# Finer waits between the Q and V projections, the first score block and the first pool-branch projection, with removal of unused semaphores

A Trainium2 kernel in raw Bass, reviewed for correctness before it was run.

## The reference

~~~python
import jax, jax.numpy as jnp
from jax import lax
import numpy as np
D_MODEL = 1024
BATCH = 1
SEQ = 512
DEPTH = 1
DEC_BATCH = 1
DEC_SEQ = 64
PAST_LEN = 1024
CHUNK = 64
N_META = 16
POOL_W = D_MODEL // 2
POOL_WINDOWS = (2, 4, 8, 16)
N_POOL_GROUPS = len(POOL_WINDOWS)
POOL_GC = POOL_W // N_POOL_GROUPS
POOL_STATE = max(POOL_WINDOWS) - 1
SB_HEADS = 8
SB_HEAD_DIM = 64
ATTN_W = SB_HEADS * SB_HEAD_DIM
QBLOCK = 128
D_FF = 4 * D_MODEL
IN_W = POOL_W + 3 * ATTN_W + 2 * D_MODEL
LN_EPS = 1e-5
ALPHA = (2.0 * DEPTH) ** 0.25
BETA_INIT = (8.0 * DEPTH) ** -0.25
SB_SCALE = SB_HEAD_DIM ** -0.5
kernel_name = "hybrid_pool_stickbreak_streaming_step"
def _layer_norm(x, g, b):
    xf = x.astype(jnp.float32)
    mu = jnp.mean(xf, axis=-1, keepdims=True)
    var = jnp.mean(jnp.square(xf - mu), axis=-1, keepdims=True)
    return ((xf - mu) * lax.rsqrt(var + LN_EPS) * g + b).astype(x.dtype)
def _multiscale_pool(u, u_past, n_past):
    B, T, C = u.shape
    full = jnp.concatenate([u_past, u], axis=1)
    csum = jnp.concatenate([jnp.zeros((B, 1, C), jnp.float32),
                            jnp.cumsum(full.astype(jnp.float32), axis=1)], axis=1)
    hi = csum[:, POOL_STATE + 1:]
    pos = jnp.arange(T)
    outs = []
    for g, w in enumerate(POOL_WINDOWS):
        sl = slice(g * POOL_GC, (g + 1) * POOL_GC)
        lo = csum[:, POOL_STATE + 1 - w: POOL_STATE + 1 - w + T, sl]
        cnt = jnp.minimum(w, n_past + pos + 1).astype(jnp.float32)[None, :, None]
        outs.append((hi[..., sl] - lo) / cnt)
    mean = jnp.concatenate(outs, axis=-1)
    pooled = (mean - u.astype(jnp.float32)).astype(u.dtype)
    return pooled, full[:, -POOL_STATE:]
def _sb_block(q_blk, q_idx, keys, vals):
    z = jnp.einsum('bqhd,bkhd->bhqk', q_blk, keys).astype(jnp.float32) * SB_SCALE
    visible = jnp.arange(keys.shape[1])[None, :] < q_idx[:, None]
    log_keep = jnp.where(visible, jax.nn.log_sigmoid(-z), 0.0)
    tail = lax.cumsum(log_keep, axis=3, reverse=True) - log_keep
    weight = jnp.where(visible, jnp.exp(jax.nn.log_sigmoid(z) + tail), 0.0)
    return jnp.einsum('bhqk,bkhd->bqhd', weight.astype(vals.dtype), vals)
def _stick_breaking_attention(q, keys, vals, n_hist):
    B, T, H, Dh = q.shape
    nblk = -(-T // QBLOCK)
    t_pad = nblk * QBLOCK
    q_pad = jnp.pad(q, ((0, 0), (0, t_pad - T), (0, 0), (0, 0)))
    q_blocks = q_pad.reshape(B, nblk, QBLOCK, H, Dh).transpose(1, 0, 2, 3, 4)
    idx_blocks = (n_hist + jnp.arange(t_pad)).reshape(nblk, QBLOCK)
    out = lax.map(lambda a: _sb_block(a[0], a[1], keys, vals), (q_blocks, idx_blocks))
    return out.transpose(1, 0, 2, 3, 4).reshape(B, t_pad, H, Dh)[:, :T]
def _layer(h, k_hist, v_hist, u_past, n_past, w_in, b_in, w_pool_grp, pool_scale, w_br_pool, w_br_attn,
           w_out, b_out, ln1_g, ln1_b, w_mlp1, b_mlp1, w_mlp2, b_mlp2, ln2_g, ln2_b):
    B, T, _ = h.shape
    z = h @ w_in + b_in
    u, q, k, v, ga, gb = jnp.split(
        z, [POOL_W, POOL_W + ATTN_W, POOL_W + 2 * ATTN_W, POOL_W + 3 * ATTN_W,
            POOL_W + 3 * ATTN_W + D_MODEL], axis=-1)
    pooled, u_state = _multiscale_pool(u, u_past, n_past)
    pooled = pooled.reshape(B, T, N_POOL_GROUPS, POOL_GC)
    pool_out = jnp.einsum('btgc,gcd->btgd', pooled, w_pool_grp).reshape(B, T, POOL_W) * pool_scale
    q = q.reshape(B, T, SB_HEADS, SB_HEAD_DIM)
    k = k.reshape(B, T, SB_HEADS, SB_HEAD_DIM)
    v = v.reshape(B, T, SB_HEADS, SB_HEAD_DIM)
    keys = jnp.concatenate([k_hist, k], axis=1)
    vals = jnp.concatenate([v_hist, v], axis=1)
    attn = _stick_breaking_attention(q, keys, vals, k_hist.shape[1]).reshape(B, T, ATTN_W)
    mix = jax.nn.sigmoid(ga) * (pool_out @ w_br_pool) + jax.nn.sigmoid(gb) * (attn @ w_br_attn)
    h = _layer_norm(ALPHA * h + (mix @ w_out + b_out), ln1_g, ln1_b)
    f = jnp.square(jax.nn.relu(h @ w_mlp1 + b_mlp1)) @ w_mlp2 + b_mlp2
    h = _layer_norm(ALPHA * h + f, ln2_g, ln2_b)
    return h, k, v, u_state
def setup_inputs(seed: int = 0) -> dict:
    key = jax.random.key(seed)
    ks = jax.random.split(key, 24)
    def nrm(k, shape, scale):
        return jax.random.normal(k, shape, jnp.float32) * scale
    return {
        "x_prompt": nrm(ks[0], (BATCH, SEQ, D_MODEL), 1.0),
        "x_sample": nrm(ks[1], (DEC_BATCH, DEC_SEQ, D_MODEL), 1.0),
        "cache_k": nrm(ks[2], (DEPTH, DEC_BATCH, PAST_LEN, SB_HEADS, SB_HEAD_DIM), 1.0),
        "cache_v": nrm(ks[3], (DEPTH, DEC_BATCH, PAST_LEN, SB_HEADS, SB_HEAD_DIM), 1.0),
        "state_pool": nrm(ks[4], (DEPTH, DEC_BATCH, POOL_STATE, POOL_W), 1.0),
        "meta": nrm(ks[5], (N_META, D_MODEL), 1.0),
        "ln_in_g": 1.0 + nrm(ks[6], (D_MODEL,), 0.05),
        "ln_in_b": nrm(ks[7], (D_MODEL,), 0.02),
        "w_in": nrm(ks[8], (DEPTH, D_MODEL, IN_W), D_MODEL ** -0.5),
        "b_in": nrm(ks[9], (DEPTH, IN_W), 0.02),
        "w_pool_grp": nrm(ks[10], (DEPTH, N_POOL_GROUPS, POOL_GC, POOL_GC), POOL_GC ** -0.5),
        "pool_scale": 1.0 + nrm(ks[11], (DEPTH, POOL_W), 0.1),
        "w_br_pool": nrm(ks[12], (DEPTH, POOL_W, D_MODEL), POOL_W ** -0.5 * BETA_INIT),
        "w_br_attn": nrm(ks[13], (DEPTH, ATTN_W, D_MODEL), ATTN_W ** -0.5 * BETA_INIT),
        "w_out": nrm(ks[14], (DEPTH, D_MODEL, D_MODEL), D_MODEL ** -0.5 * BETA_INIT),
        "b_out": nrm(ks[15], (DEPTH, D_MODEL), 0.02),
        "ln1_g": 1.0 + nrm(ks[16], (DEPTH, D_MODEL), 0.05),
        "ln1_b": nrm(ks[17], (DEPTH, D_MODEL), 0.02),
        "w_mlp1": nrm(ks[18], (DEPTH, D_MODEL, D_FF), D_MODEL ** -0.5 * BETA_INIT),
        "b_mlp1": nrm(ks[19], (DEPTH, D_FF), 0.02),
        "w_mlp2": nrm(ks[20], (DEPTH, D_FF, D_MODEL), D_FF ** -0.5 * BETA_INIT),
        "b_mlp2": nrm(ks[21], (DEPTH, D_MODEL), 0.02),
        "ln2_g": 1.0 + nrm(ks[22], (DEPTH, D_MODEL), 0.05),
        "ln2_b": nrm(ks[23], (DEPTH, D_MODEL), 0.02),
    }
def reference(x_prompt, x_sample, cache_k, cache_v, state_pool, meta, ln_in_g, ln_in_b, w_in, b_in,
              w_pool_grp, pool_scale, w_br_pool, w_br_attn, w_out, b_out, ln1_g, ln1_b,
              w_mlp1, b_mlp1, w_mlp2, b_mlp2, ln2_g, ln2_b):
    B = x_prompt.shape[0]
    meta_rows = jnp.broadcast_to(meta.astype(x_prompt.dtype)[None], (B, N_META, D_MODEL))
    hp = _layer_norm(jnp.concatenate([meta_rows, x_prompt], axis=1), ln_in_g, ln_in_b)
    hs = _layer_norm(x_sample, ln_in_g, ln_in_b)
    kp_l, vp_l, up_l, ks_l, vs_l, us_l = [], [], [], [], [], []
    for l in range(DEPTH):
        wl = (w_in[l], b_in[l], w_pool_grp[l], pool_scale[l], w_br_pool[l], w_br_attn[l], w_out[l], b_out[l],
              ln1_g[l], ln1_b[l], w_mlp1[l], b_mlp1[l], w_mlp2[l], b_mlp2[l], ln2_g[l], ln2_b[l])
        zero_hist = jnp.zeros((B, 0, SB_HEADS, SB_HEAD_DIM), hp.dtype)
        zero_pool = jnp.zeros((B, POOL_STATE, POOL_W), hp.dtype)
        hp, kp, vp, up = _layer(hp, zero_hist, zero_hist, zero_pool, 0, *wl)
        hs, ks_, vs_, us = _layer(hs, cache_k[l], cache_v[l], state_pool[l], POOL_STATE, *wl)
        kp_l.append(kp); vp_l.append(vp); up_l.append(up)
        ks_l.append(ks_); vs_l.append(vs_); us_l.append(us)
    y_prompt = hp[:, N_META:]
    return (y_prompt, hs, jnp.stack(kp_l), jnp.stack(vp_l), jnp.stack(up_l),
            jnp.stack(ks_l), jnp.stack(vs_l), jnp.stack(us_l))
_drawn_inputs = setup_inputs
def setup_inputs(seed=0):
    import zlib
    import numpy as np
    out = dict(_drawn_inputs(seed))
    spreads = {}
    factors = {'cache_k': 8.0,
     'cache_v': 3.957,
     'state_pool': 4.142,
     'ln_in_b': 2.737,
     'pool_scale': 3.919,
     'b_out': 3.435,
     'ln1_b': 2.84,
     'b_mlp1': 6.828,
     'b_mlp2': 3.356,
     'ln2_b': 2.912}
    for name, (base, spread) in spreads.items():
        noise = np.random.default_rng([zlib.crc32(name.encode()), seed]).standard_normal(out[name].shape)
        drawn = base * np.exp(spread * noise) if base else spread * noise
        out[name] = __import__('jax').numpy.asarray(drawn.astype(out[name].dtype))
    for name, factor in factors.items():
        out[name] = (out[name] * factor).astype(out[name].dtype)
    return out
~~~

## The kernel before

This version passed the check below.

Parts that the change does not touch are left out, as marked.

~~~python
from contextlib import ExitStack
import concourse.bass as bass
from concourse import mybir
F32 = mybir.dt.float32
F32R = mybir.dt.float32r
BF16 = mybir.dt.bfloat16
ALU = mybir.AluOpType
ACT = mybir.ActivationFunctionType
P = 128
D_MODEL, META, SEQ, DEC, PAST = 1024, 16, 512, 64, 1024
HEADS, HD = 8, 64
ATTN_W, POOL_W, D_FF = HEADS * HD, 512, 4096
POOL_WINDOWS = (2, 4, 8, 16)
STATE = max(POOL_WINDOWS) - 1
T = META + SEQ + DEC
TA = SEQ + DEC
HT, HA = T // 2, TA // 2
KC = D_MODEL // P
PAIRS = HEADS // 2
ALPHA = 2.0 ** 0.25
SB_SCALE = HD ** -0.5
LN_EPS = 1e-5
NEG = -1.0e30
BANK = 512
EXP_AND_LN, SIGMOIDS = 6, 2
UNIT = KC * P
U_K, U_Q, U_V, U_U, U_GATE, U_BR, U_OUT = 0, 4, 8, 12, 16, 32, 40
U_MLP1, U_MLP2 = (48, 80), (64, 96)
UNITS = 112
RAW, SPLIT = 4, 2
N_K, N_Q, N_U, N_GATE, N_BR, N_OUT = 0, 4, 8, 12, 28, 36
N_MLP1, N_MLP2 = (44, 68), (60, 84)
FH = D_FF // P // 2
V_BIN, V_PSCALE, V_BOUT = 0, 32, 36
V_LNIN_G, V_LNIN_B, V_LN1_G, V_LN1_B, V_LN2_G, V_LN2_B = 44, 52, 60, 68, 76, 84
V_B1, V_B2, V_COUNT = 92, 124, 132
C_U, C_Q, C_K, C_GATE = 0, 4, 8, 16
QS = [max(0, P * b - META) for b in range(5)]
QW = [SEQ - q for q in QS]
OFF = [sum(QW[:b]) for b in range(5)]
ZP = sum(QW)
ZS = 3 * BANK
SLOTS = 4
TAIL = T - P
SAMPLE_BLOCKS = [(8, 7, 6), (5, 4, 3), (2, 1, 0)]
ITEMS = 3 + HEADS
def pieces(i):
    return [(p * BANK, (p + 1) * BANK) for p in range(3)] if i < 3 else [(OFF[2], ZP), (0, OFF[2])]
def split_at(i, p):
    return (3 * i + p) % SLOTS * BANK if i < 3 else pieces(i)[p][0]
def pieces_before(i):
    return sum(len(pieces(j)) for j in range(i))
def adds(i, p):
    return 2 if i >= 3 or (i and p == 0) else 1 if p else 0
def adds_upto(i, p):
    return sum(adds(j, q) for j in range(i + 1) for q in range(len(pieces(j))) if (j, q) <= (i, p))
_halves = [(u, h) for u in range(U_U, U_BR) for h in range(2)]
BEFORE = [_halves[4 * i - 2:4 * i + 1] for i in range(1, ITEMS - 1)]
BEFORE = [[]] + BEFORE + [_halves[-2:]]
AFTER = [_halves[:2]] + [_halves[4 * i + 1:4 * i + 2] for i in range(1, ITEMS - 1)] + [[]]
LAG = 4
SHIFT_AFTER = ((), (), (0,), (1, 2), (3, 4), (5,))
UP = META + SEQ
UT = UP + STATE + DEC
def bank_pieces(dst, n):
    at = 0
    while at < n:
        w = min(n - at, BANK - (dst + at) % BANK)
        yield dst + at, at, w
        at += w
def encoder_step(nc, x, wstream, vecs_d, bv_d, kc_d, vc_d, state_d, wpool_d, y_out, k_out, v_out, s_out):
    with ExitStack() as ctx:
        base = 16512
        def sb(name, shape, dt, at):
            return nc.alloc_sbuf_tensor_at(name, [P] + shape, dt, offset=base + 4 * at)
        def sem(name):
            return ctx.enter_context(nc.semaphore(name))
        raw = sb("raw", [RAW, UNIT], F32, 0)
        whi = sb("whi", [SPLIT, UNIT], F32R, 4096)
        wlo = sb("wlo", [SPLIT, UNIT], F32R, 6144)
        h_hi = sb("h_hi", [KC, T], F32R, 8192)
        h_lo = sb("h_lo", [KC, T], F32R, 12928)
        bv = sb("bv", [ATTN_W], F32, 17664)
        tri = sb("tri", [P], F32, 18176)
        below = sb("below", [P], F32, 18304)
        tri_r = sb("tri_r", [P], F32R, 18432)
        below_r = sb("below_r", [P], F32R, 18560)
        ident = sb("ident", [P], BF16, 18688)
        mask_diag = sb("mask_diag", [P], BF16, 18752)
        mask_tail = sb("mask_tail", [META], BF16, 18816)
        mask_new = sb("mask_new", [HEADS, DEC], BF16, 18824)
        vecs = sb("vecs", [V_COUNT], F32, 19080)
        bq8 = sb("bq8", [4], F32, 19216)
        b1_now = sb("b1_now", [4], F32, 19224)
        wpool = sb("wpool", [4, P], F32, 19232)
        A0 = 19744
        kcache = sb("kcache", [PAIRS, PAST], F32, A0)
        vcache = sb("vcache", [8, ATTN_W], F32, A0 + 4096)
        gates = sb("gates", [2, KC, TA], F32, A0)
        k_t = sb("k_t", [PAIRS, T], F32, A0 + 9216)
        q_t = sb("q_t", [HEADS, TA], F32, A0 + 11584)
        v_t = sb("v_t", [5, ATTN_W], F32, A0 + 16192)
        attn_hi = sb("attn_hi", [PAIRS, TA], F32R, A0 + 18752)
        attn_lo = sb("attn_lo", [PAIRS, TA], F32R, A0 + 21056)
        u_t = sb("u_t", [4, UT], F32, A0 + 23360)
        sa = sb("sa", [ZS], F32, A0 + 25848)
# ... lines 107 to 121 left out
        z = ctx.enter_context(nc.psum_tensor("z", [P, 3, BANK], F32))
        xo = ctx.enter_context(nc.psum_tensor("xo", [P, 2, BANK], F32))
        lin = ctx.enter_context(nc.psum_tensor("lin", [P, 2, BANK], F32))
        small = ctx.enter_context(nc.psum_tensor("small", [P, BANK], F32))
        zf = z[:, :, :].rearrange("p b n -> p (b n)")
        vecs_in, bv_in, wpool_in = sem("vecs_in"), sem("bv_in"), sem("wpool_in")
        kc_in, vc_in, state_in = sem("kc_in"), sem("vc_in"), sem("state_in")
        x_in = [[sem(f"x_in{h}_{k}") for k in range(KC // 2)] for h in range(2)]
        unit_in = [sem(f"unit_in{s}") for s in range(RAW)]
        hi_split, lo_split = sem("hi_split"), sem("lo_split")
        half_done, unit_done = sem("half_done"), sem("unit_done")
        bank_free = [sem("bank_free0"), sem("bank_free1")]
        made, consts = sem("made"), sem("consts")
        q_zero, bq8_done = sem("q_zero"), sem("bq8_done")
        v_ready, k_stored, v_stored, s_stored, y_stored = (
            sem("v_ready"), sem("k_stored"), sem("v_stored"), sem("s_stored"), sem("y_stored"))
        qk_done, abs_done, expn_done, ln_done, sp_done = (
            sem("qk_done"), sem("abs_done"), sem("expn_done"), sem("ln_done"), sem("sp_done"))
        sphi_done, splo_done, run_done, tri_done, w_done, pv_done = (
            sem("sphi_done"), sem("splo_done"), sem("run_done"), sem("tri_done"), sem("w_done"), sem("pv_done"))
        attn_hi_done, attn_lo_done = sem("attn_hi_done"), sem("attn_lo_done")
        win_done, ust_done, pooled = sem("win_done"), sem("ust_done"), sem("pooled")
        pool_mm, pool_scaled, pool_hi_done, pool_lo_done = (
            sem("pool_mm"), sem("pool_scaled"), sem("pool_hi_done"), sem("pool_lo_done"))
        sig_done, br_gated, br_summed, mix_hi_done, mix_lo_done = (
            sem("sig_done"), sem("br_gated"), sem("br_summed"), sem("mix_hi_done"), sem("mix_lo_done"))
        prepared = sem("prepared")
        shift1_done = sem("shift1_done")
        hi_added = sem("hi_added")
        pair_added, pair_sq_added = sem("pair_added"), sem("pair_sq_added")
        b1_loaded, ln2_added = sem("b1_loaded"), sem("ln2_added")
        relu_done, f_hi_done, f_sq_done, f_lo_done = (
            sem("relu_done"), sem("f_hi_done"), sem("f_sq_done"), sem("f_lo_done"))
        class Norm:
            def __init__(self, name, width, r_at, tmp_at, g, b, col, direct, by_dve, sq_slots=2):
                self.w, self.hw, self.g, self.b, self.col = width, width // 2, g, b, col
                self.direct, self.by_dve = direct, by_dve
                self.r = sb(name + "_r", [KC, width], F32, A0 + r_at)
                t = [sb(f"{name}_{s}", [n, width], F32, A0 + tmp_at + o * width)
                     for s, n, o in (("shift", 1, 0), ("sum", 1, 1), ("sumsq", 1, 2), ("mean", 1, 3),
                                     ("var", 1, 4), ("rstd", 1, 5), ("sq", sq_slots, 6))]
                self.shift, self.sum, self.sumsq, self.mean, self.var, self.rstd, self.sq = t
                names = ["shift_mm", "shift", "half_sq", "terms", "msq", "mean", "var", "guess", "rstd", "centred_v",
                         "centred_g", "scaled", "hi"]
                if name != "ln_in":
                    names += ["res", "d", "sq", "sum", "sumsq"]
                if name != "ln2":
                    names += ["lo"]
                self.s = {s: sem(f"{name}_{s}") for s in names}
                self.half_d = [sem(f"{name}_half_d{h}") for h in range(2)] if name == "ln_in" else None
                last = KC - direct
                self.terms = last if direct else KC // 2
                self.per = {"half_sq": last, "terms": self.terms, "msq": 1, "mean": 1, "var": 2, "guess": 3, "rstd": 2,
                            "scaled": KC, "hi": KC, "lo": KC, "centred_v": by_dve[0], "centred_g": KC - by_dve[0]}
            def count(self, name, h, n):
                return self.s[name], h * self.per[name] + n
            def d_ready(self, h, i):
# ... lines 179 to 201 left out
        def _(sp):
            def load_unit(q4, j, first=False):
                if not first:
                    sp.wait_ge(lo_split, (q4 - 1) * RAW + j + 1)
# ... lines 206 to 232 left out
        def _(pe):
            def split_ready(q4, j):
                pe.wait_ge(lo_split, 4 * q4 + j + 1)
            def product(out, j, k, hi, lo, first, last):
# ... lines 237 to 239 left out
                return pe.matmul(out, w_l, hi, start=False, stop=last)
            def linear(q4, j, n, hi, lo, col, hw, chunk0=0, chunk_ready=None, part=(True, True)):
                split_ready(q4, j)
                opens, closes = part
# ... lines 244 to 287 left out
            def norm_sums(ln, h, k0=None):
                c = ln.cols(h)
                if ln.direct:
                    pe.wait_ge(ln.s["sum"], ln.direct - 1)
                    pe.matmul(ln.mean_bank(h), inv_d[:, :], ln.sum[:, 0, c], start=True, stop=False)
                    pe.wait_ge(ln.s["sumsq"], ln.direct - 1)
                    pe.matmul(ln.sq_bank(h), inv_d[:, :], ln.sumsq[:, 0, c], start=True, stop=False)
                for i, k in enumerate(range(ln.direct, KC)):
                    pe.wait_ge(*ln.d_ready(h, i))
                    pe.matmul(ln.mean_bank(h), inv_d[:, :], ln.r[:, k, c], start=(k == 0), stop=(k == KC - 1))
# ... lines 298 to 301 left out
            def pair_sums(h):
                c = ln_in.cols(h)
                for p in range(KC // 2):
# ... lines 305 to 307 left out
                    start, stop = p == 0, p == KC // 2 - 1
                    pe.wait_ge(pair_added, h * (KC // 2) + p + 1)
                    pe.matmul(ln_in.mean_bank(h), inv_d[:, :], pair_sum[p % 3][:, 0, c], start=start, stop=stop)
                    pe.wait_ge(pair_sq_added, h * (KC // 2) + p + 1)
                    pe.matmul(ln_in.sq_bank(h), inv_d[:, :], ln_in.sq[:, 2 * p, c], start=start, stop=stop)\
                        .then_inc(ln_in.s["terms"], 1)
# ... lines 314 to 321 left out
            for m in range(4):
                linear(1, m, N_Q + m, h_hi, h_lo, META, HA)
            def values():
                for j in range(4):
                    split_ready(2, j)
                    for c in range(2):
                        k = 2 * j + c
                        m_h = whi[:, j % SPLIT, bass.ts(c, ATTN_W)]
                        m_l = wlo[:, j % SPLIT, bass.ts(c, ATTN_W)]
                        for t in range(5):
                            t0 = min(t * P, TAIL)
                            hi, lo = h_hi[:, k, t0:t0 + P], h_lo[:, k, t0:t0 + P]
                            pe.matmul(v_bank(t), hi, m_h, start=(k == 0), stop=False)
                            pe.matmul(v_bank(t), hi, m_l, start=False, stop=False)
                            last = pe.matmul(v_bank(t), lo, m_h, start=False, stop=(k == KC - 1))
                    last.then_inc(unit_done, 1)
            def linear_half(u, h):
                if u < U_GATE:
                    n, col, hw = N_U + u - U_U, 0, HT
                else:
                    n, col, hw = N_GATE + u - U_GATE, META, HA
                if h == 0:
                    split_ready(u // 4, u % 4)
                if u == U_U:
                    pe.wait_ge(v_ready, 5)
                pe.wait_ge(bank_free[h], n)
                c = slice(col + h * hw, col + (h + 1) * hw)
                for k in range(KC):
                    last = product(lin[:, h, 0:hw], u, k, h_hi[:, k, c], h_lo[:, k, c], k == 0, k == KC - 1)
                last.then_inc(half_done if h == 0 else unit_done, 1)
            def scores(i):
                if i == 0:
                    pe.wait_ge(bank_free[0], N_Q + 4)
                    pe.wait_ge(bank_free[1], N_Q + 4)
                    pe.wait_ge(kc_in, 16)
                    pe.wait_ge(made, 10)
                    pe.wait_ge(consts, 1)
                else:
                    pe.wait_ge(w_done, 2 * i)
                if i < 3:
                    for pos, b in enumerate(SAMPLE_BLOCKS[i]):
                        for p in range(PAIRS):
                            keys = k_t[:, p, TAIL:T] if b == 8 else kcache[:, p, bass.ts(b, P)]
                            last = pe.matmul(z[:, pos, bass.ts(p, P)], keys, q_t[:, 2 * p:2 * p + 2, SEQ:TA],
                                             start=(p == 0), stop=(b != 8), skip_group_check=True)
                        if b == 8:
                            last = pe.matmul(z[:, pos, :], ident[:, :],
                                             mask_new[:, :, :].rearrange("p h q -> p (h q)"),
                                             start=False, stop=True, skip_group_check=True)
                    last.then_inc(qk_done, 1)
                    return
                h = i - 3
                for b in range(5):
                    k0 = min(b * P, TAIL)
                    for dst, at, w in bank_pieces(OFF[b], QW[b]):
                        pe.matmul(zf[:, dst:dst + w], k_t[:, h // 2, k0:k0 + P],
                                  q_t[:, h, QS[b] + at:QS[b] + at + w],
                                  start=(dst % BANK == 0), stop=True, skip_group_check=True)
                for b in range(5):
                    mask = mask_diag[:, META:P] if b == 0 else mask_diag[:, :] if b < 4 else mask_tail[:, :]
                    for dst, at, w in bank_pieces(OFF[b], mask.shape[-1]):
                        last = pe.matmul(zf[:, dst:dst + w], ident[:, :], mask[:, at:at + w],
                                         start=False, stop=True, skip_group_check=True)
                last.then_inc(qk_done, 1)
            def subtract(dst, stationary, src, n):
                for d, at, w in bank_pieces(dst, n):
                    for part in (sp_hi, sp_lo):
                        last = pe.matmul(zf[:, d:d + w], stationary[:, :], part[:, src + at:src + at + w],
                                         start=False, stop=True, skip_group_check=True)
                return last
            def suffix_sums(i):
                if i < 3:
                    for p in range(3):
                        pe.wait_ge(splo_done, pieces_before(i) + p + 1)
                        last = subtract(p * BANK, tri_r, split_at(i, p), BANK)
                        if i or p:
                            last = subtract(p * BANK, below_r, split_at(*((i, p - 1) if p else (i - 1, 2))), BANK)
                    last.then_inc(tri_done, 1)
                    return
                for b in range(4, -1, -1):
                    if b == 4:
                        pe.wait_ge(splo_done, pieces_before(i) + 1)
                    if b == 1:
                        pe.wait_ge(splo_done, pieces_before(i) + 2)
                    if b < 4:
                        last = subtract(OFF[b], tri_r, OFF[b], QW[b])
                    if b < 3:
                        last = subtract(OFF[b] + QS[b + 1] - QS[b], below_r, OFF[b + 1], QW[b + 1])
                    if b >= 3:
                        const = tri if b == 4 else below
                        dst = OFF[b] + QS[4] - QS[b]
                        pe.matmul(zf[:, dst:dst + QW[4]], const[:, :], sa[:, OFF[4]:ZP], start=False, stop=True,
                                  skip_group_check=True)
                last.then_inc(tri_done, 1)
            def weighted_values(i):
                pe.wait_ge(w_done, 2 * i + 1)
                if i < 3:
                    if i == 0:
                        pe.wait_ge(vc_in, 16)
                    for pos, b in enumerate(SAMPLE_BLOCKS[i]):
                        if pos == 1:
                            pe.wait_ge(w_done, 2 * i + 2)
                        for p in range(PAIRS):
                            vals = v_t[:, 4, bass.ts(p, P)] if b == 8 else vcache[:, b, bass.ts(p, P)]
                            last = pe.matmul(small[:, bass.ts(p, P)], vals,
                                             sa[:, pos * BANK + p * P:pos * BANK + (p + 1) * P],
                                             start=(b == 8 and p == 0), stop=(b == 0), skip_group_check=True)
                else:
                    h = i - 3
                    if h >= 2:
                        pe.wait_ge(attn_lo_done, 2 + h - 1)
                    for b in range(5):
                        if b == 1:
                            pe.wait_ge(w_done, 2 * i + 2)
                        last = pe.matmul(xo[:, h % 2, QS[b]:SEQ], v_t[:, b, bass.ts(h // 2, P)],
                                         sa[:, OFF[b]:OFF[b] + QW[b]],
                                         start=(b == 0), stop=(b == 4), skip_group_check=True)
                last.then_inc(pv_done, 1)
            def pool_group(s):
                pe.wait_ge(pooled, 1)
                pe.wait_ge(wpool_in, 16)
                pe.wait_ge(attn_lo_done, 2)
                if s:
                    pe.wait_ge(pool_scaled, s)
                if s < 4:
                    pe.matmul(small[:, :], wpool[:, s, :], u_t[:, s, META:UP], start=True, stop=True)\
                        .then_inc(pool_mm, 1)
                else:
                    for g in range(4):
                        last = pe.matmul(small[:, bass.ts(g, DEC)], wpool[:, g, :], u_t[:, g, UP + STATE:UT],
                                         start=(g == 0), stop=True, skip_group_check=True)
                    last.then_inc(pool_mm, 1)
            def branch_pool(m, h):
                if h == 0:
                    split_ready(U_BR // 4 + m // 4, m % 4)
                pe.wait_ge(bank_free[h], N_BR + m)
                for k in range(4):
                    product(lin[:, h, 0:HA], m, k, pool_hi[:, k, h * HA:(h + 1) * HA],
                            pool_lo[:, k, h * HA:(h + 1) * HA], k == 0, k == 3)
            def branch_attn(m, h):
# ... lines 462 to 466 left out
                last.then_inc(half_done if h == 0 else unit_done, 1)
            for i in range(ITEMS):
                scores(i)
                if i == 0:
                    values()
                for u, h in BEFORE[i]:
                    linear_half(u, h)
                if i == ITEMS - 2:
                    pool_group(3)
                suffix_sums(i)
# ... lines 477 to 493 left out
            for m in range(6):
                linear(U_OUT // 4 + m // 4, m % 4, N_OUT + m, mix_hi, mix_lo, 0, HA,
                       chunk_ready=(lambda k, h: pe.wait_ge(mix_lo_done, 2 * k + h + 1)) if m == 0 else None)
                if m == 1:
                    pe.wait_ge(ln1.s["res"], 1)
# ... lines 499 to 502 left out
            for s in range(2):
# ... lines 504 to 511 left out
                def mlp2(it, units=4):
                    for j in range(units):
                        pe.wait_ge(f_lo_done, 2 * FH * s + FH * (j % 2 + 1))
                        linear(U_MLP2[s] // 4 + it, j, N_MLP2[s] + 2 * it + j // 2, f_hi, f_lo, 0, HA,
                               chunk0=KC * (j % 2), part=(j % 2 == 0, j % 2 == 1))
# ... lines 517 to 546 left out
        def _(act):
# ... lines 548 to 599 left out
            for k in range(KC):
                square_half(ln_in, k, 0)
                if k == 5:
                    act.wait_ge(ln_in.s["shift_mm"], 2)
                    nc.scalar.activation(ln_in.shift[:, 0, ln_in.cols(1)], ln_in.shift_bank(1), ACT.Copy,
                                         scale=D_MODEL / P).then_inc(shift1_done, 1)
            for k in range(4):
                square_half(ln_in, k, 1)
# ... lines 608 to 641 left out
            for m in range(4):
                split_next(1, m)
                act.wait_ge(half_done, N_Q + m + 1)
                for e in range(2):
                    rows = slice(64 * e, 64 * e + 64)
# ... lines 647 to 731 left out
            def gate(m):
                for g in range(2):
                    nc.scalar.activation(gates[:, g, m, :], gates[:, g, m, :], ACT.Sigmoid).then_inc(sig_done, 1)
            gate(0)
            for m in range(8):
                if m:
                    split_next(U_BR // 4 + m // 4, m % 4)
                for h in range(2):
                    act.wait_ge(br_summed, 2 * m + h + 1)
                    nc.scalar.activation(mix_hi[:, m, h * HA:(h + 1) * HA], br_a[:, h, :], ACT.Copy)\
                        .then_inc(mix_hi_done, 1)
                    if h == 0 and m < 7:
                        gate(m + 1)
# ... lines 745 to 775 left out
            def hidden_tile(e, h):
                if h:
                    act.wait_ge(f_lo_done, e + 1)
                    act.wait_ge(unit_done, U_MLP1[0] + e + 1)
                else:
# ... lines 781 to 784 left out
                nc.scalar.activation(f_hi[:, e, h * HA:(h + 1) * HA], relu_t[:, e, :],
                                     ACT.Square).then_inc(f_hi_done, 1)
            load_b1(V_B1)
            act.wait_ge(b1_loaded, 1)
# ... lines 789 to 797 left out
            def hidden(s, it):
# ... lines 799 to 802 left out
                for j in range(2 if first else 0, 4):
                    c = 4 * it + j
                    split_next(U_MLP1[s] // 4 + it, j)
                    for h in range(2):
                        if h == 0:
                            act.wait_ge(f_lo_done, 2 * (FH * s + c))
                            act.wait_ge(half_done, N_MLP1[s] + c + 1)
                        else:
# ... lines 811 to 815 left out
                        nc.scalar.activation(f_hi[:, bass.ds(c, 1), h * HA:(h + 1) * HA], relu_t[:, h:h + 1, :],
                                             ACT.Square).then_inc(f_hi_done, 1)
            for s in range(2):
                if s == 0:
# ... lines 820 to 865 left out
        def _(dve):
# ... lines 867 to 932 left out
            def add_pair(p, h):
# ... lines 934 to 937 left out
                tt(pair_sum[p % 3][:, 0, c], ln_in.r[:, 2 * p, c], ln_in.r[:, 2 * p + 1, c], ALU.add)\
                    .then_inc(pair_added, 1)
            def add_pair_sq(p, h):
                c, slot = ln_in.cols(h), 2 * p
                dve.wait_ge(*ln_in.count("half_sq", h, 2 * p + 2))
                tt(ln_in.sq[:, slot, c], ln_in.sq[:, slot, c], ln_in.sq[:, slot + 1, c], ALU.add)\
                    .then_inc(pair_sq_added, 1)
            norm_shift(ln_in, 0)
            dve.wait_ge(ln_in.s["shift"], 1)
# ... lines 947 to 997 left out
            def softplus(i):
# ... lines 999 to 1007 left out
                for p, (a, b) in enumerate(pieces(i)):
# ... lines 1009 to 1016 left out
                    elif p:
                        add(slice(a, b), sa[:, a - BANK:a], True)
                    elif i:
                        prev = split_at(i - 1, 2)
                        add(slice(a, b), sp_hi[:, prev:prev + BANK].bitcast(F32), True)
                        add(slice(a, b), sp_lo[:, prev:prev + BANK].bitcast(F32), False)
            def sums_lo(i):
                for p, (a, b) in enumerate(pieces(i)):
                    dve.wait_ge(sphi_done, pieces_before(i) + p + 1)
                    at = split_at(i, p)
                    tt(sp_lo[:, at:at + b - a], sa[:, a:b], sp_hi[:, at:at + b - a].bitcast(F32), ALU.subtract)\
                        .then_inc(splo_done, 1)
            def head_out_lo(i):
                if i == 2:
                    for e in range(2):
                        rows = slice(64 * e, 64 * e + 64)
                        dve.wait_ge(attn_hi_done, e + 1)
                        src = small[rows, :].rearrange("p (c n) -> p c n", c=PAIRS)[:, :, 64 * e:64 * e + 64]
                        tt(attn_lo[rows, :, SEQ:TA], src, attn_hi[rows, :, SEQ:TA].bitcast(F32), ALU.subtract)\
                            .then_inc(attn_lo_done, 1)
# ... lines 1037 to 1042 left out
            def after_half(u, h):
                if h == 0:
                    return
                dve.wait_ge(unit_done, u + 1)
                if u < U_GATE:
                    m = u - U_U
                    add_bias(u_t[:, m, HT:UP], lin[:, 1, 0:UP - HT], V_BIN + C_U + m)
                    add_bias(u_t[:, m, UP + STATE:UT], lin[:, 1, UP - HT:HT], V_BIN + C_U + m, bank_free[1])
                else:
                    m = u - U_GATE
                    add_bias(gates[:, m // KC, m % KC, HA:TA], lin[:, 1, 0:HA], V_BIN + C_GATE + m, bank_free[1])
                split((u + 2) // 4, (u + 2) % 4)
            def pool_scale(s):
                dve.wait_ge(pool_mm, s + 1)
                if s < 4:
                    nc.vector.tensor_scalar(u_t[:, s, META:UP], small[:, :], vec(V_PSCALE + s), None, ALU.mult)\
                        .then_inc(pool_scaled, 1)
                else:
                    for g in range(4):
                        last = nc.vector.tensor_scalar(u_t[:, g, UP + STATE:UT], small[:, bass.ts(g, DEC)],
                                                       vec(V_PSCALE + g), None, ALU.mult)
                    last.then_inc(pool_scaled, 1)
            def values_out():
                dve.wait_ge(unit_done, U_V + 4)
                dve.wait_ge(bv_in, 16)
                for t in range(5):
                    tt(v_t[:, t, :], v_bank(t), bv[:, :], ALU.add).then_inc(v_ready, 1)
            def pool_lo_part(piece, cols, src):
                dve.wait_ge(pool_hi_done, piece + 1)
                tt(pool_lo[:, :, cols], src, pool_hi[:, :, cols].bitcast(F32), ALU.subtract)\
                    .then_inc(pool_lo_done, 1)
            split(2, 1)
            for i in range(ITEMS):
                softplus(i)
                if i == 0:
                    split(2, 2)
                sums_lo(i)
                for u, h in BEFORE[i]:
                    after_half(u, h)
                if i == 0:
                    split(2, 3)
                    split(3, 0)
                    values_out()
                    split(3, 1)
                if i == ITEMS - 2:
                    pool_scale(3)
                if i == ITEMS - 1:
                    pool_lo_part(0, slice(0, SEQ), u_t[:, :, META:UP])
                    pool_lo_part(1, slice(SEQ, TA), u_t[:, :, UP + STATE:UT])
                for u, h in AFTER[i]:
                    after_half(u, h)
                head_out_lo(i)
                if ITEMS - 5 <= i <= ITEMS - 3:
                    pool_scale(i - (ITEMS - 5))
                if i == ITEMS - 2:
                    pool_scale(4)
            for m in range(8):
                for h in range(2):
                    cols = slice(h * HA, (h + 1) * HA)
                    dve.wait_ge(half_done, N_BR + m + 1) if h == 0 else dve.wait_ge(unit_done, U_BR + m + 1)
                    dve.wait_ge(sig_done, 2 * m + 2)
                    if m:
                        dve.wait_ge(mix_lo_done, 2 * m + h - 1)
                    tt(br_a[:, h, :], lin[:, h, 0:HA], gates[:, 0, m, cols], ALU.mult)
                    tt(br_b[:, h, :], xo[:, h, 0:HA], gates[:, 1, m, cols], ALU.mult).then_inc(bank_free[h], 1)
                    dve.wait_ge(bank_free[h], N_BR + m + 1)
                    tt(br_a[:, h, :], br_a[:, h, :], br_b[:, h, :], ALU.add).then_inc(br_summed, 1)
                    if h == 0 and m:
                        split_next(U_BR // 4 + m // 4, m % 4)
                    dve.wait_ge(mix_hi_done, 2 * m + h + 1)
                    tt(mix_lo[:, m, cols], br_a[:, h, :], mix_hi[:, m, cols].bitcast(F32), ALU.subtract)\
                        .then_inc(mix_lo_done, 1)
            def add_residual(m):
                for part, done in ((h_hi, hi_added), (h_lo, ln1.s["res"])):
                    stt(out=ln1.r[:, m, :], in0=part[:, m, META:T].bitcast(F32), scalar=ALPHA,
                        in1=ln1.r[:, m, :], op0=ALU.mult, op1=ALU.add).then_inc(done, 1)
                    dve.wait_ge(done, m + 1)
            def prepare(m):
                n = 2 * (m - 6)
                h_cols = slice(META, T)
                nc.vector.tensor_scalar(ln1.r[:, m, :], h_hi[:, m, h_cols].bitcast(F32), ALPHA, None, ALU.mult)\
                    .then_inc(prepared, 1)
                dve.wait_ge(prepared, n + 1)
                stt(out=ln1.r[:, m, :], in0=h_lo[:, m, h_cols].bitcast(F32), scalar=ALPHA, in1=ln1.r[:, m, :],
                    op0=ALU.mult, op1=ALU.add).then_inc(prepared, 1)
            for m in range(6):
                split_next(U_OUT // 4 + m // 4, m % 4)
# ... lines 1130 to 1142 left out
                if m in (3, 4):
                    dve.wait_ge(prepared, 4)
                    tt(ln1.r[:, m + 3, :], ln1.r[:, m + 3, :], ln1.shift[:, 0, :], ALU.subtract)\
                        .then_inc(prepared, 1)
            def out_half(m, h):
                if h == 0:
# ... lines 1149 to 1152 left out
                stt(out=ln1.r[:, m, c], in0=lin[:, m - 6, 0:HA], scalar=vec(V_BOUT + m), in1=ln1.r[:, m, c],
                    op0=ALU.add, op1=ALU.add).then_inc(bank_free[m - 6], 1)
            dve.wait_ge(prepared, 6)
            out_half(6, 0)
            out_half(7, 0)
# ... lines 1158 to 1169 left out
            def hidden_tile(e, h):
                i = 2 * h + e
                dve.wait_ge(bank_free[e], N_MLP1[0] + h + 1)
                tt(relu_sq[:, e, :], relu_t[:, e, :], relu_t[:, e, :], ALU.mult).then_inc(f_sq_done, 1)
                dve.wait_ge(f_sq_done, i + 1)
                dve.wait_ge(f_hi_done, i + 1)
                tt(f_lo[:, e, h * HA:(h + 1) * HA], relu_sq[:, e, :],
                   f_hi[:, e, h * HA:(h + 1) * HA].bitcast(F32), ALU.subtract).then_inc(f_lo_done, 1)
            hidden_tile(0, 0)
            hidden_tile(1, 0)
# ... lines 1180 to 1182 left out
            def hidden(s, it):
                first = isinstance(it, int)
                for j in range(2 if first else 0, 4):
                    c = 4 * it + j
                    split_next(U_MLP1[s] // 4 + it, j)
                    for h in range(2):
                        dve.wait_ge(bank_free[h], N_MLP1[s] + c + 1)
                        tt(relu_sq[:, h, :], relu_t[:, h, :], relu_t[:, h, :], ALU.mult).then_inc(f_sq_done, 1)
                        dve.wait_ge(f_sq_done, 2 * (FH * s + c) + h + 1)
                        dve.wait_ge(f_hi_done, 2 * (FH * s + c) + h + 1)
                        cols = slice(h * HA, (h + 1) * HA)
                        tt(f_lo[:, bass.ds(c, 1), cols], relu_sq[:, h:h + 1, :],
                           f_hi[:, bass.ds(c, 1), cols].bitcast(F32), ALU.subtract).then_inc(f_lo_done, 1)
            for s in range(2):
                if s == 0:
# ... lines 1198 to 1272 left out
        def _(pool):
# ... lines 1274 to 1280 left out
            def lo_part(u):
                pool.wait_ge(hi_split, u + 1)
                nc.gpsimd.tensor_tensor(wlo[:, u % SPLIT, :], raw[:, u % RAW, :],
                                        whi[:, u % SPLIT, :].bitcast(F32), ALU.subtract).then_inc(lo_split, 1)
            pool.wait_ge(shift1_done, 1)
            for k in range(KC):
                pool.wait_ge(x_in[1][k // 2], 16)
# ... lines 1288 to 1295 left out
            nc.gpsimd.memset(below[:, :], -1.0).then_inc(made, 1)
            nc.gpsimd.memset(ident[:, :], 0.0).then_inc(made, 1)
            pool.wait_ge(made, 4)
            nc.gpsimd.affine_select(out=tri[:, :], in_=tri[:, :], compare_op=ALU.is_ge, fill=0.0, base=0,
# ... lines 1300 to 1305 left out
            nc.gpsimd.memset(mask_tail[:, :], 0.0)
            nc.gpsimd.memset(mask_new[:, :, :], 0.0).then_inc(win_done, 1)
            pool.wait_ge(win_done, 1)
            nc.gpsimd.affine_select(out=mask_diag[:, :], in_=mask_diag[:, :], compare_op=ALU.is_ge, fill=NEG,
# ... lines 1310 to 1327 left out
            pool.dma_start(k_out, k_t[:, :, :]).then_inc(k_stored, 16)
            pool.wait_ge(v_ready, 5)
            pool.dma_start(v_out[0:4 * P, :].rearrange("(t p) d -> p t d", p=P), v_t[:, 0:4, :])\
                .then_inc(v_stored, 16)
# ... lines 1332 to 1385 left out
def kernel(**inputs):
# ... lines 1387 to 1416 left out
    args = [nc.dram_tensor(n, v.shape, F32, kind="ExternalInput").ap() for n, v in arrays.items()]
    outs = {"y": (P, KC, TA), "k_new": (P, PAIRS, T), "v_new": (T, ATTN_W), "state_new": (P, 4, 2 * STATE)}
    args += [nc.dram_tensor(n, s, F32, kind="ExternalOutput").ap() for n, s in outs.items()]
# ... lines 1420 to 1428 left out
~~~

## The change

The change lets the tensor engine start sooner around the first attention item. Scores for the sample rows are now issued pair by pair, so each pair waits only for its own Q chunk. The value tiles are evacuated with the two `lin` banks first, so the first U half-projection can begin after one or two tiles instead of five, and the full wait on the values moves to the first weighted sum. Two semaphores that are no longer needed are dropped, and the half-unit schedule is written more directly.

~~~diff
--- before.py
+++ after.py
@@ -53,12 +53,11 @@
 def adds(i, p):
     return 2 if i >= 3 or (i and p == 0) else 1 if p else 0
 def adds_upto(i, p):
     return sum(adds(j, q) for j in range(i + 1) for q in range(len(pieces(j))) if (j, q) <= (i, p))
-_halves = [(u, h) for u in range(U_U, U_BR) for h in range(2)]
-BEFORE = [_halves[4 * i - 2:4 * i + 1] for i in range(1, ITEMS - 1)]
-BEFORE = [[]] + BEFORE + [_halves[-2:]]
-AFTER = [_halves[:2]] + [_halves[4 * i + 1:4 * i + 2] for i in range(1, ITEMS - 1)] + [[]]
+HALVES = [(u, h) for u in range(U_U, U_BR) for h in range(2)]
+BEFORE = [[]] + [HALVES[4 * i - 2:4 * i + 1] for i in range(1, ITEMS - 1)] + [HALVES[-2:]]
+AFTER = [HALVES[:2]] + [HALVES[4 * i + 1:4 * i + 2] for i in range(1, ITEMS - 1)] + [[]]
 LAG = 4
 SHIFT_AFTER = ((), (), (0,), (1, 2), (3, 4), (5,))
 UP = META + SEQ
 UT = UP + STATE + DEC
@@ -142,17 +141,14 @@
         attn_hi_done, attn_lo_done = sem("attn_hi_done"), sem("attn_lo_done")
         win_done, ust_done, pooled = sem("win_done"), sem("ust_done"), sem("pooled")
         pool_mm, pool_scaled, pool_hi_done, pool_lo_done = (
             sem("pool_mm"), sem("pool_scaled"), sem("pool_hi_done"), sem("pool_lo_done"))
-        sig_done, br_gated, br_summed, mix_hi_done, mix_lo_done = (
-            sem("sig_done"), sem("br_gated"), sem("br_summed"), sem("mix_hi_done"), sem("mix_lo_done"))
-        prepared = sem("prepared")
-        shift1_done = sem("shift1_done")
-        hi_added = sem("hi_added")
-        pair_added, pair_sq_added = sem("pair_added"), sem("pair_sq_added")
+        sig_done, br_summed, mix_hi_done, mix_lo_done = (
+            sem("sig_done"), sem("br_summed"), sem("mix_hi_done"), sem("mix_lo_done"))
+        shift1_done, pair_added, pair_sq_added = sem("shift1_done"), sem("pair_added"), sem("pair_sq_added")
+        hi_added, prepared = sem("hi_added"), sem("prepared")
         b1_loaded, ln2_added = sem("b1_loaded"), sem("ln2_added")
-        relu_done, f_hi_done, f_sq_done, f_lo_done = (
-            sem("relu_done"), sem("f_hi_done"), sem("f_sq_done"), sem("f_lo_done"))
+        f_hi_done, f_sq_done, f_lo_done = sem("f_hi_done"), sem("f_sq_done"), sem("f_lo_done")
         class Norm:
             def __init__(self, name, width, r_at, tmp_at, g, b, col, direct, by_dve, sq_slots=2):
                 self.w, self.hw, self.g, self.b, self.col = width, width // 2, g, b, col
                 self.direct, self.by_dve = direct, by_dve
@@ -342,33 +338,33 @@
                     n, col, hw = N_GATE + u - U_GATE, META, HA
                 if h == 0:
                     split_ready(u // 4, u % 4)
                 if u == U_U:
-                    pe.wait_ge(v_ready, 5)
+                    pe.wait_ge(v_ready, h + 1)
                 pe.wait_ge(bank_free[h], n)
                 c = slice(col + h * hw, col + (h + 1) * hw)
                 for k in range(KC):
                     last = product(lin[:, h, 0:hw], u, k, h_hi[:, k, c], h_lo[:, k, c], k == 0, k == KC - 1)
                 last.then_inc(half_done if h == 0 else unit_done, 1)
             def scores(i):
                 if i == 0:
-                    pe.wait_ge(bank_free[0], N_Q + 4)
-                    pe.wait_ge(bank_free[1], N_Q + 4)
                     pe.wait_ge(kc_in, 16)
                     pe.wait_ge(made, 10)
                     pe.wait_ge(consts, 1)
                 else:
                     pe.wait_ge(w_done, 2 * i)
                 if i < 3:
-                    for pos, b in enumerate(SAMPLE_BLOCKS[i]):
-                        for p in range(PAIRS):
+                    for p in range(PAIRS):
+                        if i == 0:
+                            pe.wait_ge(bank_free[0], N_Q + p + 1)
+                            pe.wait_ge(bank_free[1], N_Q + p + 1)
+                        for pos, b in enumerate(SAMPLE_BLOCKS[i]):
                             keys = k_t[:, p, TAIL:T] if b == 8 else kcache[:, p, bass.ts(b, P)]
                             last = pe.matmul(z[:, pos, bass.ts(p, P)], keys, q_t[:, 2 * p:2 * p + 2, SEQ:TA],
                                              start=(p == 0), stop=(b != 8), skip_group_check=True)
-                        if b == 8:
-                            last = pe.matmul(z[:, pos, :], ident[:, :],
-                                             mask_new[:, :, :].rearrange("p h q -> p (h q)"),
-                                             start=False, stop=True, skip_group_check=True)
+                    if i == 0:
+                        last = pe.matmul(z[:, 0, :], ident[:, :], mask_new[:, :, :].rearrange("p h q -> p (h q)"),
+                                         start=False, stop=True, skip_group_check=True)
                     last.then_inc(qk_done, 1)
                     return
                 h = i - 3
                 for b in range(5):
@@ -417,8 +413,9 @@
                 pe.wait_ge(w_done, 2 * i + 1)
                 if i < 3:
                     if i == 0:
                         pe.wait_ge(vc_in, 16)
+                        pe.wait_ge(v_ready, 5)
                     for pos, b in enumerate(SAMPLE_BLOCKS[i]):
                         if pos == 1:
                             pe.wait_ge(w_done, 2 * i + 2)
                         for p in range(PAIRS):
@@ -1064,9 +1061,9 @@
                     last.then_inc(pool_scaled, 1)
             def values_out():
                 dve.wait_ge(unit_done, U_V + 4)
                 dve.wait_ge(bv_in, 16)
-                for t in range(5):
+                for t in (2, 3, 4, 0, 1):
                     tt(v_t[:, t, :], v_bank(t), bv[:, :], ALU.add).then_inc(v_ready, 1)
             def pool_lo_part(piece, cols, src):
                 dve.wait_ge(pool_hi_done, piece + 1)
                 tt(pool_lo[:, :, cols], src, pool_hi[:, :, cols].bitcast(F32), ALU.subtract)\
~~~

## The check

The check is the build for the chip, then a run in the instruction-level simulator with its race detector on. The run must end, and the outputs must be finite and agree with the reference within bounds. The ways it can end:

A. it passes
B. a data race: two accesses to the same memory (SBUF, PSUM or DRAM) that nothing orders, a PSUM bank conflict among them
C. a semaphore race: a wait that different increments can meet, or an increment or clear that is not ordered with a wait and can change what the wait sees
D. deadlock or hang: instructions wait on each other for ever, whether the build finds the cycle, the simulator stops, or the run times out
E. NaN or inf turns up in an output or on the way
F. wrong values: finite, but they differ from the reference by more than the check allows
G. a read of memory that was never written or still holds another tile's data, or an access out of bounds
H. the build refuses the kernel: no space, an operand or instruction that the hardware rules do not allow, or a check of the builder such as low-precision accumulation
I. the chip stops the program with an error

## The review, before the run

**`lin` banks reused for U after the values (most risk).** `values()` writes five accumulators, `v_bank(0..4)`. `z` holds item 0, so the five are the two `xo` banks, the two `lin` banks and `small`.
- The body of `v_bank` is not shown. Declaration order `xo`, `lin`, `small` makes tiles 2 and 3 `lin[0]` and `lin[1]`.
- DVE now evacuates `for t in (2, 3, 4, 0, 1)`, each with `.then_inc(v_ready, 1)`. Count 1 means `lin[0]` is read, and count 2 means `lin[1]` is read.
- PE waits `pe.wait_ge(v_ready, h + 1)` before writing `lin[:, h]`, which matches exactly. Meanwhile DVE reads other banks, so there is no bank conflict.
- All five increments come from DVE in program order, so each threshold has one meaning.

**Consumers that relied on the old wait for 5.**
- `v_t`, `small` and `xo` are next touched by `weighted_values`. Item 0 now has `pe.wait_ge(v_ready, 5)` before its first matmul, which covers the read of `v_t[:, 4]` and the write to `small`.
- Heads use `xo` only from item 3, later in PE order.
- The Pool store still waits for 5.
- The earlier U evacuation writes `u_t` at A0+23360. `v_t` ends at A0+18752, so they are disjoint.

**Scores of item 0.**
- Pair `p` reads `q_t[:, 2p:2p+2, SEQ:TA]`, which is Q chunk `m = p`. Columns 512–575 lie in half 1, since HA = 288.
- It waits for both `bank_free` counters at `N_Q + p + 1`, that is 5, 6, 7, 8. Each Q projection takes one count per bank, after its evacuation.
- PE already passes counts 4–7 inside the Q projections, so only pair 3 waits anew. Chunk 3 writes heads 6 and 7, disjoint from pairs 0–2.
- The last wait is 8 on both banks, so `values()` still enters `lin` only when it is free.
- The zero rows of `q_t` have no direct PE wait here in either version. They must be ordered through the engine that evacuates Q, presumably before its first chunk.
- `k_t` is complete, because Q chunk 0 needs count 4. Any earlier `z` use by the input norm precedes the end of the K projection.

**PSUM flags after the loop swap.**
- Each bank still sees `p == 0` first with `start=True`, which clears only that bank. Pairs 1–3 then overwrite disjoint columns whose bits are clear.
- The Trainium skill's page "PSUM — Partial Sum Buffer" gives a zero region of one bank by the written quadrants, so interleaving three banks is harmless.
- The mask matmul on `z[:, 0, :]` follows all pairs, so it adds. Block 8 occurs only in `SAMPLE_BLOCKS[0]` at position 0, so `if i == 0` equals the old `if b == 8`.
- `qk_done` still rises once per item, on the last matmul. Items 1 and 2 keep `w_done, 2 * i`.

**`gates` over `kcache`.** `gates` shares A0 with `kcache`. The first gate half is index 8, in `BEFORE[2]`, after `scores(2)` in PE order. The new pair order does not alter that.

**Deadlock.**
- DVE reaches `values_out` after `softplus(0)`, `sums_lo(0)`, `split(2, 3)` and `split(3, 0)`. It then needs `unit_done` 12, which `values()` supplies before any U half.
- `split_ready(3, 0)` needs `split(3, 0)`, which stands before `values_out`. Nothing there waits on `weighted_values(0)`, so there is no cycle.

**Renames and removed semaphores.**
- `HALVES` has 40 entries. Slices [:2], [2:5], [5:6], …, [34:37], [37:38], [38:40] equal the old lists.
- `br_gated` is unused in the shown branch code, which waits on `bank_free`. DVE waits for the relu through `bank_free` too. A leftover use in omitted lines would fail at build.

**Numerics.** The products and their operands are the same, each score column receives the same contributions, and the evacuation order of the values affects no sum.

The place that deserves the least trust is the pairing of `v_ready` counts 1 and 2 with `lin[0]` and `lin[1]`, as it rests on the unseen `v_bank`.

A 88%, B 4%, C 2%, D 1%, E 0.5%, F 2%, G 1%, H 1.4%, I 0.1%.

Forecast: A.

## The result

The version passed the check.

## Which parts matter

Each of these was run through the same check:

- the change without its part at lines 146 to 154 (from `sig_done, br_gated, br_summed, mix_hi_done, mix_lo_done = (`) of the kernel before: passed the check
- the change without its part at lines 346 to 355 (from `pe.wait_ge(v_ready, 5)`) of the kernel before: passed the check
- the change without its part at lines 367 to 370 (from `if b == 8:`) of the kernel before: gave wrong values ("output 0 (1, 512, 1024): relative error 5.554e-07 (under 2e-2 is asked for); farthest at (0, 97, 916): 0.972922146320343 for 0.9729250073432922 / output 1 (1, 64, 1024): relative error 1.366e-01 (under 2e-2 is asked for); farthest at (0, 0, 868): -1.9994101524353027 for -0.8502318263053894 / output 2 (1, 1, 528, 8, 64): relative error 4.410e-07 (under 2e-2 is asked for); farthest at (0, 0, 217, 0, 12): 2.3325445652008057 for 2.332548141479492")

## Why

**The mask matmul, the one part a run proves necessary.** The score loop of items 0 to 2 now has the pair loop outside and `for pos, b in enumerate(SAMPLE_BLOCKS[i])` inside. The mask is added once, after both loops, under `if i == 0:`.

The run without this part keeps the old `if b == 8:` at its old depth. That depth now lies in the body of `for p in range(PAIRS)`, after the inner loop has ended. There `b` holds the last block of the item: 6, 3 or 0. The test is never true, so `mask_new` is never added.

The numbers agree with that. Output 1, the sample rows, has "relative error 1.366e-01", while outputs 0 and 2, which are prompt outputs, stay at 5.554e-07 and 4.410e-07. Block 8 is `k_t[:, p, TAIL:T]`, with `TAIL` 464 and `T` 592. Of its 128 keys, columns 464 to 527 belong to the prompt, and the rest are the sample's own new keys. Without the mask, sample queries also weigh keys they must not see. `if i == 0` is right because 8 stands only in `SAMPLE_BLOCKS[0]`, at position 0, which matches `z[:, 0, :]`.

**Accumulation under the swapped loops.** Each of the three `z` banks gets its `start=(p == 0)` matmul before any other of the item. Pairs 1 to 3 write other columns of that bank without `start`. The mask comes last in the PE's order and adds to all 512 columns. The pass confirms the values.

**Q chunks.** Pair `p` waits for both `bank_free` counters at `N_Q + p + 1`, so 5, 6, 7 and 8, and reads `q_t[:, 2 * p:2 * p + 2, SEQ:TA]`. The final 8 stands before `values()` in PE order, so it still protects `lin`, whose last Q evacuation it counts. Waiting for `N_Q + p` would leave out the count of the last Q evacuation before pair 3 reads heads 6 and 7 and before `values()` enters `lin`; not run.

**The values and the first U half.** DVE evacuates tiles in the order `(2, 3, 4, 0, 1)`, one `v_ready` increment each. PE waits for `h + 1` before it writes `lin[:, h]`. This is sound if tiles 2 and 3 lie in `lin[0]` and `lin[1]`, which the comparison of orders suggests; the body of `v_bank` is left out. Keeping the old order `range(5)` with the new waits would free other tiles first; not run.

The old wait for 5 also covered later accesses. `weighted_values(0)` now has `pe.wait_ge(v_ready, 5)` before it reads `v_t[:, 4]` and writes `small`. Dropping that line is not run.

**What the other runs say.** Restoring lines 346 to 355 (the wait for all five tiles and the full `bank_free` waits up front) passed. The per-pair waits stay in that run but are already met. The restored waits are stricter, so this shows that the earlier starts are not needed for correctness; that the finer waits are sufficient in the simulator comes from the pass of the whole change with the race detector on. Restoring the removed semaphores also passed, so they play no part in the result.

**Not settled.** No run removes a new wait on its own. Nothing shown measures whether the change saves time.

## On a chip

The new waits let the PE write one `lin` bank while DVE still reads other value tiles, so on a chip it stays clear of `PSUM_COLLISION` only while those tiles lie in other banks. The Trainium skill's page "PSUM — Partial Sum Buffer" says that two engines accessing one bank and quadrant at the same time raise that error; that the tiles lie in separate banks rests on the code, with `v_bank` left out, and no chip run is shown.

## The review in hindsight

The forecast was right. The step that a run bears on most directly is "Block 8 occurs only in `SAMPLE_BLOCKS[0]` at position 0, so `if i == 0` equals the old `if b == 8`", together with the note that the mask follows all pairs. The run without that part shows that the values depend on it.

The review ranked the `v_ready` pairing as least trusted and said it rested on an unseen body, which is fair. It did not remark, and for its forecast did not need to, that the old condition, left at its old depth in the swapped nest, would read a finished loop's `b` and go dead. This is the concrete slip that this rewrite invites, and the shown code was enough to find it.

## What to carry to other kernels

When a change swaps two nested loops, follow every statement that stood after the inner one: if it stays after the inner loop, a test on the loop variable that has become the inner one now sees only its last value, and the block under it can silently vanish. A dropped mask can leave finite values and may harm only some of the outputs, so compare each output separately. When a full wait is split into finer counts, match each count to what the producer's order has released by then, and list every later reader or writer that leaned on the full wait.
